# A change to a kernel

A Trainium2 kernel in Tile. Each change is traced through the code before it is run; then its result is given, and at the end why.

## The inputs

From the reference program:

~~~python
D_MODEL = 1024
BATCH = 1
SEQ = 1024
DEPTH = 1
DEC_BATCH = 8
DEC_SEQ = 1
PAST_LEN = 8192
PAGE_SIZE = 128
N_HEADS = 8
HEAD_DIM_K = 128
HEAD_DIM_V = 128
QK_DIM = N_HEADS * HEAD_DIM_K
V_DIM = N_HEADS * HEAD_DIM_V
QKV_DIM = 2 * QK_DIM + V_DIM
SHORT_CONV = 4
CHUNK = 64
CONF_DIM = D_MODEL // 2
CONF_CONV = 31
D_FF = 2816
FFN_CONV = 3
IN_COLS = QKV_DIM + V_DIM + 2 * N_HEADS + 2 * CONF_DIM + 2 * D_MODEL
NORM_EPS = 1e-6
kernel_name = "hybrid_gated_deltanet_conformer_convffn_step"
_first_inputs = setup_inputs
_narrow_inputs = setup_inputs
~~~

The reference program's inputs, by name, type and shape:

~~~text
x_prompt: float32 [1, 1024, 1024]
x_sample: float32 [8, 1, 1024]
state_delta: float32 [1, 8, 8, 128, 128]
state_qkv_conv: float32 [1, 8, 3, 3072]
state_conf_conv: float32 [1, 8, 30, 512]
state_ffn_conv: float32 [1, 8, 2, 5632]
norm_mix_w: float32 [1, 1024]
w_in: float32 [1, 1024, 7184]
conv_qkv_w: float32 [1, 4, 3072]
a_log: float32 [1, 8]
dt_bias: float32 [1, 8]
delta_norm_w: float32 [1, 128]
w_o_delta: float32 [1, 1024, 1024]
conf_conv_w: float32 [1, 31, 512]
conf_conv_b: float32 [1, 512]
conf_ln_w: float32 [1, 512]
conf_ln_b: float32 [1, 512]
w_o_conf: float32 [1, 512, 1024]
w_out: float32 [1, 1024, 1024]
norm_ffn_w: float32 [1, 1024]
w_up: float32 [1, 1024, 5632]
ffn_conv_w: float32 [1, 3, 5632]
ffn_conv_b: float32 [1, 5632]
w_down: float32 [1, 2816, 1024]
norm_final_w: float32 [1024]
~~~

## The kernel

This version passes the check below. Parts that the changes do not touch are left out, as marked.

~~~python
from contextlib import ExitStack
import numpy as np
import concourse.bass as bass
import concourse.tile as tile
from concourse import mybir
F32 = mybir.dt.float32
F32R = mybir.dt.float32r
I32 = mybir.dt.int32
AF = mybir.ActivationFunctionType
ALU = mybir.AluOpType
PSUM = bass.MemoryType.PSUM
DRAM = bass.MemoryType.DRAM
P = 128
D = 1024
KT = D // P
T = 1024
NB = 8
NT = T + NB
TH = 344
NTH = 3
NH = 8
NC = T // P
HB = 32
CONF = 512
CI = CONF // P
CW = 31
SC = 4
FF = 2816
NF = FF // P
FW = 3
EPS = 1e-6
Q = NT // 4
HB2 = 2 * Q
KH = KT // 2
FH = NF // 2
MAGIC = 1597463007.0
ZP = 3
QS = float(P) ** -0.5
C_ID = 0
C_TRI = 128
C_X0 = 256
C_MEAN = C_X0 + 256
C_N = C_MEAN + 128
C_MID = C_N
C_SUF = C_MID + 128
C_ALL = C_SUF + 128
IN_SHAPES = dict(
# ... lines 48 to 54 left out
OUT_SHAPES = dict(
# ... lines 56 to 58 left out
def body(tc, I, O):
    nc = tc.nc
    top = ExitStack()
    R = dict(reuse_waits="tile")
    def mul(out, a, b):
        nc.vector.tensor_tensor(out=out, in0=a, in1=b, op=ALU.mult)
    def add(out, a, b):
        nc.vector.tensor_tensor(out=out, in0=a, in1=b, op=ALU.add)
    def sub(out, a, b):
        nc.vector.tensor_tensor(out=out, in0=a, in1=b, op=ALU.subtract)
    def stt(out, a, s, b, op0, op1):
        nc.vector.scalar_tensor_tensor(out=out, in0=a, scalar=s, in1=b, op0=op0, op1=op1)
    def split(hi, lo, x):
        nc.scalar.copy(hi, x)
        sub(lo, x, hi.bitcast(F32))
    with top:
        top.enter_context(tc.manual_schedule(engines={mybir.EngineType.PE}))
        dram = top.enter_context(tc.tile_pool(name="dram", bufs=1, space=DRAM))
        cp = top.enter_context(tc.tile_pool(name="const", bufs=1, side="left", **R))
        wst, ast, mst = ExitStack(), ExitStack(), ExitStack()
        wp = wst.enter_context(tc.tile_pool(name="wp", bufs=2, side="left", **R))
        ap = ast.enter_context(tc.tile_pool(name="act", bufs=1, side="left", **R))
        mmp = mst.enter_context(tc.tile_pool(name="mmp", bufs=2, space=PSUM, **R))
        const = cp.tile([P, C_N], F32, name="const")
        ident = const[:, C_ID:C_ID + P]
        ones = cp.tile([P, P], F32, name="ones")
# ... lines 85 to 88 left out
        nrm = cp.tile([P, 3, KT], F32, name="nrm")
        th = [(t * TH, TH, TH if t < 2 else T - 2 * TH) for t in range(NTH)]
        def rsqrt(out, x, pool, shape, iters=3):
            t = pool.tile(shape, F32, tag="rs_t", name="rs_t")
            nc.vector.tensor_scalar(out=out.bitcast(I32), in0=x.bitcast(I32), scalar1=-0.5, scalar2=MAGIC,
                                    op0=ALU.mult, op1=ALU.add)
            for _ in range(iters):
                mul(t, out, out)
                stt(t, t, -0.5, x, ALU.mult, ALU.mult)
                stt(out, t, 1.5, out, ALU.add, ALU.mult)
# ... lines 99 to 114 left out
        def load_w(src, pool, htag="whi", ltag="wlo", bufs=3):
            kt = src.shape[1]
            hi = pool.tile([P, kt, P], F32R, tag=htag, name="whi", bufs=bufs)
            lo = pool.tile([P, kt, P], F32R, tag=ltag, name="wlo", bufs=bufs)
            return split_w(src, hi, lo)
        def split_w(src, hi, lo):
            kt = src.shape[1]
            for k in range(0, kt, 4):
                raw = wp.tile([P, 4, P], F32, tag="wraw", name="wraw")
                nc.sync.dma_start(raw, src[:, k:k + 4, :])
                nc.scalar.copy(hi[:, k:k + 4], raw)
                weng["e"].tensor_tensor(out=lo[:, k:k + 4], in0=raw, in1=hi[:, k:k + 4].bitcast(F32), op=ALU.subtract)
            return hi, lo
        def next_w():
            while wstate["i"] < wstate["n"] and len(wstate["ready"]) < 3:
                wstate["ready"].append(load_w(wlist[wstate["i"]], wp))
                wstate["i"] += 1
            return wstate["ready"].pop(0)
        bg = []
        def tick():
            for job in list(bg):
                if job["wait"] > 1:
                    job["wait"] -= 1
                    continue
                try:
                    job["wait"] = int(2 * (next(job["gen"]) or 1))
                except StopIteration:
                    job["done"] = True
                    bg.remove(job)
        def spawn(gen, wait=1):
            job = dict(gen=gen, wait=wait, done=False)
            bg.append(job)
            return job
        def finish(job):
            while not job["done"]:
                tick()
        def gemm(ps, w, rhs, kt, sel=None):
# ... lines 152 to 164 left out
        def mmtile():
            return mmp.tile([P, TH], F32, tag="mm", name="mm")
        cst = ExitStack()
        cf = cst.enter_context(tc.tile_pool(name="conf", bufs=1, side="left", **R))
        hhi = [ap.tile([P, KT, TH], F32R, tag=f"ahi{t}", name=f"hhi{t}") for t in range(NTH)]
        hlo = [ap.tile([P, KT, TH], F32R, tag=f"alo{t}", name=f"hlo{t}") for t in range(NTH)]
        def hrhs(t):
            return (lambda k: hhi[t][:, k, :]), (lambda k: hlo[t][:, k, :])
        def col_rsqrt_g(pool, ps1, ps2, acc, w, scale, wait=4, urgent=False):
# ... lines 174 to 176 left out
            r = pool.tile([P, nj], F32, tag="nrm_r", name="nrm_r", bufs=2)
            x = pool.tile([P, nj], F32, tag="nrm_x", name="nrm_x", bufs=2)
# ... lines 179 to 195 left out
        cqw = cp.tile([P, NH, 3, SC], F32, name="cqw")
        ccw = cp.tile([P, CI, CW], F32, name="ccw")
        ccv = cp.tile([P, 3, CI], F32, name="ccv")
        dnw = cp.tile([P, 1], F32, name="dnw")
        bab = cp.tile([16, 1], F32, name="bab")
        alog = cp.tile([P, NH], F32, name="alog")
        d_gc = dram.tile([2, NH * NC, P], F32, name="d_gc")
        d_dec = dram.tile([2, NB, NH], F32, name="d_dec")
        d_og = dram.tile([NH, P, T], F32, name="d_og")
        d_c = dram.tile([CI, P, T], F32, name="d_c")
        d_ga = dram.tile([KT, P, NT], F32, name="d_ga")
        d_gb = dram.tile([KT, P, NT], F32, name="d_gb")
        d_ch = dram.tile([CI, P, NT], F32, name="d_ch")
        d_vn = dram.tile([NH, NB, P], F32, name="d_vn")
        d_x1 = dram.tile([KT, P, NT], F32, name="d_x1")
        d_y = dram.tile([NF, P, NT], F32, name="d_y")
        hs = ExitStack()
        dp = hs.enter_context(tc.tile_pool(name="dp", bufs=1, side="right", **R))
        zdec = dp.tile([P, NH, NB], F32, name="zdec")
        cdec = dp.tile([P, CI, NB], F32, name="cdec")
        bdec = dp.tile([P, NB, NH], F32, name="bdec")
        adec = dp.tile([P, NB, NH], F32, name="adec")
        od = dp.tile([P, NH, NB], F32, name="od")
        ogd = dp.tile([P, NH, NB], F32, name="ogd")
        sgp = hs.enter_context(tc.tile_pool(name="sgp", bufs=4, side="right", **R))
        hstk = ExitStack()
        flags = dict()
        Xs = []
        hp = hstk.enter_context(tc.tile_pool(name="hp", bufs=1, side="right", **R))
        pst = hs.enter_context(tc.tile_pool(name="pst", bufs=3, space=PSUM, **R))
        psc = hs.enter_context(tc.tile_pool(name="psc", bufs=1, space=PSUM, **R))
        qpo = hp.tile([P, 24, SC - 1], F32, name="qpo")
        cpo = cf.tile([P, CI, CW - 1], F32, name="cpo")
        tt = hp.tile([P, NC, P], F32, name="tt")
        nc.gpsimd.memset(tt, 0.0)
        def trp():
            return pst.tile([P, 512], F32, tag="tr", name="tr")
        def load_x(t, between={}):
            t0 = t * TH
            slots = ((hp, "vs", 1), (hp, "am", 2), (hp, "vb", 1), (hp, "oo", 1)), \
                ((hp, "vT", 1), (hp, "ab", 1), (hp, "gr", 1), (hp, "Sb", 1)), \
                ((hp, "zT", 1), (hp, "am", 2), (hp, "pt", 2), (hp, "kt", 1))
            xs_ = [p.tile([P, 2, TH], F32, tag=g, name="xt", bufs=b) for p, g, b in slots[t]]
            for k in range(0, KT, 2):
                nc.sync.dma_start(xs_[k // 2], I["xT"][k:k + 2, :, t0:t0 + TH].rearrange("k p t -> p k t"))
                if k in between:
                    between[k]()
            return [xs_[k // 2][:, k % 2, :] for k in range(KT)]
        def apply1(t, xk, rb, pk=()):
            for k in range(KT):
                stt(xk[k], xk[k], nrm[:, 0, k:k + 1], rb, ALU.mult, ALU.mult)
                nc.scalar.copy(hhi[t][:, k, :], xk[k])
            for k in range(KT):
                ins = (nc.gpsimd if k in pk else nc.vector).tensor_tensor(
                    out=hlo[t][:, k, :], in0=xk[k], in1=hhi[t][:, k, :].bitcast(F32), op=ALU.subtract)
            return ins
        last = {}
        def norm1(t, xk, acc, wait):
            if wait:
                yield wait
            rb = yield from col_rsqrt_g(hp, trp, trp, acc, TH, 1.0 / D, 4, True)
            last[t] = apply1(t, xk, rb, () if t == 1 else (2, 4, 6))
        w0, w1, w2 = [[wp.tile([P, KT, P], F32R, tag=g, name=g, bufs=3) for g in ("whi", "wlo")] for _ in range(3)]
        raw0 = [wp.tile([P, 4, P], F32, tag="wraw", name="wraw") for _ in range(2)]
        raw1 = cf.tile([P, KT, P], F32, tag="cacc", name="raw1")
        raw2 = hp.tile([P, KT, P], F32, tag="kT", name="raw2", bufs=2)
        acc1, acc2 = [hp.tile([P, 2, TH], F32, tag="kT", name="accs", bufs=2)[:, i, :] for i in range(2)]
        acc0 = hp.tile([P, TH], F32, tag="xs", name="acc0")
        sqt = [hp.tile([P, TH], F32, tag="raw", name="sq", bufs=2) for _ in range(2)]
        qs = [hp.tile([P, 2, TH], F32, tag="qT", name="sq", bufs=2) for _ in range(2)]
        sqt += [qs[0][:, 0, :], qs[0][:, 1, :], qs[1][:, 0, :]]
        acc1b = qs[1][:, 1, :]
        def raw_load(i):
            return lambda: nc.sync.dma_start(raw0[i], wlist[0][:, 4 * i:4 * i + 4, :])
        def sq_add(acc, x, first, eng=nc.gpsimd):
            if first:
                nc.scalar.activation(acc, x, AF.Square)
                return
            sq = sqt.pop(0)
            sqt.append(sq)
            nc.scalar.activation(sq, x, AF.Square)
            eng.tensor_tensor(out=acc, in0=acc, in1=sq, op=ALU.add)
        def split_h(w, raw, i):
            split(w[0][:, 4 * i:4 * i + 4], w[1][:, 4 * i:4 * i + 4], raw)
        with tc.manual_schedule(engines={mybir.EngineType.DVE, mybir.EngineType.Activation}):
            dmy = hp.tile([P, 1], F32, tag="fx", name="dmy")
# ... lines 282 to 311 left out
        NG = NH * NC
        bcol = hp.tile([P, NH, NC], F32, name="bcol")
        gcc = hp.tile([P, NH, NC], F32, name="gcc")
        gam = hp.tile([P, NH, NC], F32, name="gam")
        eg = hp.tile([P, NH, NC], F32, name="eg")
        gl = hp.tile([P, NH, NC], F32, name="gl")
        def tiles3(todo):
            for t in range(NTH):
                for w, ev in todo:
                    ps = mmtile()
                    gemm(ps, w, hrhs(t), KT)
                    ev(t, ps, *th[t])
        def first_tiles(evs):
            rb0 = hp.tile([P, TH], F32, tag="zs", name="rb0")
            ws = []
            nj = {}
            def norm0():
                rb = yield from col_rsqrt_g(hp, trp, trp, acc0, TH, 1.0 / D, 4, True)
                nc.scalar.copy(rb0, rb)
            def renorm0():
                yield 6
                with tc.issue_after(last[2].ins):
                    apply1(0, x0, rb0, (2, 4, 6))
# ... lines 335 to 374 left out
        def beta_alpha(bas):
            scr = hp.tile([P, T], F32, tag="vs", name="scr")
            used = dict(n=0)
            cum = hp.tile([P, 2, P], F32, tag="kt", name="cum")
            nc.sync.dma_start(cum.rearrange("p a b -> p (a b)"), I["const"][:, C_N:C_ALL])
            mid, suf = cum[:, 0], cum[:, 1]
            def carve(*sh):
                n = int(np.prod(sh))
                o, used["n"] = used["n"], used["n"] + n
                v = scr[:, o:o + n]
                return v.rearrange("p (c e) -> p c e", e=sh[-1]) if len(sh) > 1 else v
# ... lines 386 to 443 left out
        def qkv_tile(h, j, dst, sq):
            w = cqw[:, h, j, :]
            raws = []
            def ev(t, ps, t0, n, npr):
                raw = hp.tile([P, SC - 1 + TH], F32, tag="raw", name="raw", bufs=2)
# ... lines 449 to 463 left out
        def z_tile(h, dst):
            def ev(t, ps, t0, n, npr):
                nc.scalar.activation(dst[:, t0:t0 + npr], ps[:, 0:npr], AF.Silu)
                if t == 2:
                    nc.scalar.activation(zdec[:, h, :], ps[:, npr:n], AF.Silu)
            tiles3([(next_w(), ev)])
        def glu_tiles(i):
            u = cf.tile([P, CW - 1 + T], F32, tag="u", name="u")
            stc = cf.tile([P, NB, CW], F32, tag="stc", name="stc")
# ... lines 473 to 475 left out
            def ev_b(t, ps, t0, n, npr, rb=None):
                sbs[t] = cf.tile([P, TH], F32, tag="sb", name="sb")
                if rb is not None:
                    mul(sbs[t], ps, rb)
                    ps = sbs[t]
                nc.scalar.activation(sbs[t], ps, AF.Tanh, scale=0.5)
                if rb is None:
                    nc.gpsimd.tensor_scalar(out=sbs[t], in0=sbs[t], scalar1=0.5, scalar2=0.5, op0=ALU.mult, op1=ALU.add)
            def ev_a(t, ps, t0, n, npr, rb=None):
                if rb is not None:
                    stt(sbs[t], sbs[t], 1.0, rb, ALU.add, ALU.mult)
                    stt(u[:, CW - 1 + t0:CW - 1 + t0 + npr], ps[:, 0:npr], 0.5, sbs[t][:, 0:npr], ALU.mult, ALU.mult)
                    return
                mul(u[:, CW - 1 + t0:CW - 1 + t0 + npr], ps[:, 0:npr], sbs[t][:, 0:npr])
                if t == 2:
                    mul(stc[:, :, CW - 1], ps[:, npr:n], sbs[t][:, npr:n])
# ... lines 492 to 497 left out
        def conf_conv(i, u, stc):
            nc.sync.dma_start(O["cs"][i], stc)
            acc = cf.tile([P, T], F32, tag="cacc", name="cacc")
# ... lines 501 to 511 left out
        CP = NT // 4
        def conf_norm():
            for q in range(4):
                t0 = q * CP
                c = cf.tile([P, CI, CP], F32, tag="u", name="c")
                scr = cf.tile([P, 3, CP], F32, tag="cacc", name="cscr")
# ... lines 518 to 540 left out
        def gate_ev(dst):
            def ev(t, ps, t0, n, npr):
                sg = sgp.tile([P, TH], F32, tag="sg", name="sg")
                nc.scalar.activation(sg, ps, AF.Tanh, scale=0.5)
                nc.scalar.dma_start(dst[:, t0:t0 + n], sg)
            return ev
        def gate(dst):
            tiles3([(next_w(), gate_ev(dst))])
        cs = [slice(c * P, (c + 1) * P) for c in range(NC)]
        def flip(src):
            ty = hp.tile([P, T], F32, tag="ty", name="ty")
            d_t = dram.tile([P, T], F32, tag="d_t", name="d_t", bufs=2)
            nc.vector.transpose(out=ty, in_=src.rearrange("p (c b r) -> p b c r", b=4, r=HB))
            nc.gpsimd.dma_start(d_t, ty)
            tv = hp.tile([P, T], F32, tag="ty", name="tv")
            dv = d_t.rearrange("(a r) (b x) -> b r a x", r=HB, b=4)
            for b in range(4):
                nc.gpsimd.dma_start(tv[HB * b:HB * (b + 1)].rearrange("p (a x) -> p a x", a=4), dv[b])
            return tv.rearrange("p (a c s) -> p c a s", a=4, c=NC)
        def turn(src):
            for half in range(2):
                g = trp()
                gv = g.rearrange("p (c i) -> p c i", i=P)
                for i in range(4):
                    nc.tensor.transpose(gv[:, i, :], src[:, cs[half * 4 + i]], ident)
                yield half, gv
        def sumsq(src, ss, h):
            if h in (0, NH - 1):
                for half, gv in turn(src):
                    for i in range(4):
                        c = half * 4 + i
                        jk = hp.tile([P, P], F32, tag="jk", name="jk")
# ... lines 573 to 577 left out
            for c in range(NC):
                jk = hp.tile([P, P], F32, tag="jk", name="jk")
                nc.scalar.activation(jk.rearrange("p (a s) -> p a s", a=4), tv[:, c], AF.Square,
                                     accum_out=ss[:, c:c + 1])
        def delta_a(X):
# ... lines 583 to 587 left out
            d_a = dram.tile([4, NC, HB, HB], F32, tag="d_a", name="d_a", bufs=2)
            d_x = dram.tile([HB, 4, NC, HB], F32, tag="d_x", name="d_x", bufs=2)
            gr = hp.tile([P, NC, P], F32, tag="gr", name="gr")
# ... lines 591 to 593 left out
            am = hp.tile([P, NC, P], F32, tag="am", name="am", bufs=2)
# ... lines 595 to 598 left out
            pt = hp.tile([P, NC, P], F32, tag="pt", name="pt", bufs=2)
# ... lines 600 to 603 left out
            ss = hp.tile([P, NC], F32, tag="ss", name="ss")
            for half in range(2):
# ... lines 606 to 610 left out
                for i in range(4):
                    c = half * 4 + i
                    jk = hp.tile([P, P], F32, tag="jk", name="jk")
# ... lines 614 to 617 left out
            rk = hp.tile([P, NC], F32, tag="rk", name="rk")
            sc = hp.tile([P, 4, NC], F32, tag="sc", name="sc", bufs=2)
# ... lines 620 to 633 left out
            ab = hp.tile([P, HB, HB], F32, tag="ab", name="ab")
# ... lines 635 to 637 left out
            xx = hp.tile([P, HB, 8], F32, tag="xx", name="xx")
            nc.gpsimd.tensor_copy(xx.rearrange("p i s -> p (i s)"), X0c)
            yield 4
            tmp = hp.tile([P, HB, 8], F32, tag="xt", name="xt")
# ... lines 642 to 648 left out
            xr = hp.tile([P, 8, HB], F32, tag="xt", name="xr")
# ... lines 650 to 652 left out
            dt = hp.tile([P, NC, HB], F32, tag="dt", name="dt")
# ... lines 654 to 658 left out
        def delta_q(X):
# ... lines 660 to 664 left out
            gr2 = hp.tile([P, NC, P], F32, tag="gr", name="gr2")
# ... lines 666 to 676 left out
            ss = hp.tile([P, NC], F32, tag="ss", name="ss")
# ... lines 678 to 681 left out
        def delta_b(X):
# ... lines 683 to 687 left out
            kt = hp.tile([P, NC, P], F32, tag="kt", name="kt")
            vs = hp.tile([P, NC, P], F32, tag="vs", name="vs")
# ... lines 690 to 712 left out
            zs = hp.tile([P, NC, HB], F32, tag="zs", name="zs")
            xs = hp.tile([P, NC, HB], F32, tag="xs", name="xs")
# ... lines 715 to 722 left out
            yield 2
            tp_ = trp()
            tv = tp_[:, 0:256].rearrange("p (c i) -> p c i", i=HB)
            for c in range(NC):
                for e in ev:
                    nc.tensor.matmul(tv[e, c, :], xs[e, c, :], zs[e, c, :], start=True, stop=True)
            with tc.high_priority():
                for e, o in zip(ev, odd):
                    nc.scalar.copy(tt[e, :, o], tv[e])
            yield 2
            t1p = trp()
            t1v = t1p.rearrange("p (c i) -> p c i", i=64)
            z2p = trp()
            z2v = z2p.rearrange("p (c i) -> p c i", i=64)
            for c in range(NC):
                nc.tensor.transpose(t1v[0:64, c, :], tt[0:64, c, 0:64], ident[0:64, 0:64])
            for c in range(NC):
                nc.tensor.matmul(z2v[0:64, c, :], am[64:128, c, 0:64], tt[64:128, c, 64:128], start=True, stop=True)
            t1 = hp.tile([64, NC, 64], F32, tag="zs", name="t1")
            z2 = hp.tile([64, NC, 64], F32, tag="xs", name="z2")
            with tc.high_priority():
                nc.scalar.copy(t1, t1v[0:64])
                nc.scalar.activation(z2, z2v[0:64], AF.Copy, scale=-1.0)
            yield 2
            t2p = trp()
            t2v = t2p.rearrange("p (c i) -> p c i", i=64)
            for c in range(NC):
                nc.tensor.matmul(t2v[0:64, c, :], t1[:, c, :], z2[:, c, :], start=True, stop=True)
            with tc.high_priority():
                nc.scalar.copy(tt[0:64, :, 64:128], t2v[0:64])
            X["merged"] = True
            yield 2
            while h > 0 and not Xs[h - 1].get("free"):
                yield
            S = None
            oo = hp.tile([P, NC, P], F32, tag="oo", name="oo")
            ms = hp.tile([P, NC], F32, tag="ms", name="ms", bufs=2)
            for c in range(NC):
                if c > 0:
                    pk = psc.tile([P, P], F32, tag="ch", name="pk")
                    nc.tensor.matmul(pk, kT[:, cs[c]], S, start=True, stop=True)
                    with tc.high_priority():
                        stt(vs[:, c, :], pk, nc1g[:, c:c + 1], vs[:, c, :], ALU.mult, ALU.add)
                    yield 1.5
                pv = psc.tile([P, P], F32, tag="ch", name="pv")
                nc.tensor.matmul(pv, tt[:, c, :], vs[:, c, :], start=True, stop=True)
                vn = hp.tile([P, P], F32, tag="vn", name="vn", bufs=2)
                with tc.high_priority():
                    nc.scalar.copy(vn, pv)
                po = psc.tile([P, P], F32, tag="o", name="po")
                if c > 0:
                    nc.tensor.matmul(po, qT[:, cs[c]], S, start=True, stop=False)
                yield 1
                psS = psc.tile([P, P], F32, tag="S", name="psS")
                nc.tensor.matmul(psS, kt[:, c, :], vn, start=True, stop=True)
                Sn = hp.tile([P, P], F32, tag="S", name="S", bufs=2)
                with tc.high_priority():
                    if c > 0:
                        stt(Sn, S, gl[:, h, c:c + 1], psS, ALU.mult, ALU.add)
                    else:
                        nc.vector.tensor_copy(Sn, psS)
                nc.tensor.matmul(po, pt[:, c, :], vn, start=c == 0, stop=True)
                S = Sn
                nc.scalar.activation(oo[:, c, :], po, AF.Square, accum_out=ms[:, c:c + 1])
                nc.scalar.copy(oo[:, c, :], po)
                yield 1.5 if c else 2
            nc.sync.dma_start(O["dp"][:, h, :], S)
            X.update(oo=oo, ms=ms, chained=True)
            X["fin"] = spawn(delta_c(X))
        def delta_c(X):
            h, oo, ms, rqs = X["h"], X["oo"], X["ms"], X["sc"][3]
            while h == NH - 1 and oglo[h] is None:
                yield
            f = hp.tile([P, NC], F32, tag="f", name="f", bufs=2)
            x = hp.tile([P, NC], F32, tag="fx", name="fx")
            stt(x, ms, 1.0 / P, rqs, ALU.mult, ALU.add)
            rsqrt(f, x, hp, [P, NC])
            yield 6
            while "zT" not in X:
                yield
            zT = X["zT"]
# ... lines 804 to 806 left out
            if 0 < h < NH - 1:
# ... lines 808 to 810 left out
                yield 4
                zv = zT.rearrange("p (c b r) -> p b c r", b=4, r=HB)
                for b in range(4):
                    stt(zv[:, b], tv[:, :, b], dnw, zv[:, b], ALU.mult, ALU.mult)
# ... lines 815 to 818 left out
            for qr in range(4):
                g = trp()[:, 0:256]
                gv = g.rearrange("p (c i) -> p c i", i=P)
                for i in range(2):
                    c = qr * 2 + i
                    nc.tensor.transpose(gv[:, i, :], oo[:, c, :], ident)
                og = oo[:, 2 * qr:2 * qr + 2, :].rearrange("p c i -> p (c i)")
                sl = slice(256 * qr, 256 * qr + 256)
                stt(og, g, dnw, zT[:, sl], ALU.mult, ALU.mult)
                if h == NH - 1:
# ... lines 829 to 833 left out
        def decode(h, sq_):
            nc.sync.dma_start(O["qs"][h], sq_)
            Sb = hp.tile([P, NB, P], F32, tag="Sb", name="Sb")
            nc.sync.dma_start(Sb, I["sdel"][h])
            qd = hp.tile([P, 3, NB], F32, tag="qd", name="qd")
            pr = hp.tile([P, 3, NB, SC], F32, tag="prd", name="prd")
            for j in range(3):
                mul(pr[:, j], sq_[:, j], cqw[:, h, j, :].unsqueeze(1).to_broadcast([P, NB, SC]))
            nc.vector.tensor_reduce(out=qd, in_=pr, op=ALU.add, axis=mybir.AxisListType.X)
            nc.scalar.activation(qd, qd, AF.Silu)
            kq = hp.tile([P, 2, NB], F32, tag="kq", name="kq")
            s2 = hp.tile([P, 2, NB], F32, tag="s2", name="s2")
            r = hp.tile([P, 16], F32, tag="rd", name="rd")
            nc.scalar.activation(s2, qd[:, 0:2, :], AF.Square)
            yield 8
            ps = trp()
            nc.tensor.matmul(ps[:, 0:16], ones, s2.rearrange("p a b -> p (a b)"), start=True, stop=True)
            x = hp.tile([P, 16], F32, tag="xd", name="xd")
            nc.vector.tensor_scalar(out=x, in0=ps[:, 0:16], scalar1=EPS, scalar2=None, op0=ALU.add)
            rsqrt(r, x, hp, [P, 16])
            mul(kq[:, 0], qd[:, 1, :], r[:, NB:16])
            stt(kq[:, 1], qd[:, 0, :], QS, r[:, 0:NB], ALU.mult, ALU.mult)
            dk = hp.tile([P, NB], F32, tag="dk", name="dk")
            mul(dk, kq[:, 0], kq[:, 1])
            yield 10
            ps = trp()
            nc.tensor.matmul(ps[:, 0:NB], ones, dk, start=True, stop=True)
            up = ps[:, 16:32].rearrange("p (b j) -> p b j", j=2)
            for b in range(NB):
                yield
                nc.tensor.matmul(up[:, b, :], Sb[:, b, :], kq[:, :, b], start=True, stop=True)
            vn = hp.tile([P, NB], F32, tag="vnd", name="vnd")
            t2 = hp.tile([P, NB], F32, tag="t2d", name="t2d")
            mul(vn, up[:, :, 0], adec[:, :, h])
            sub(vn, qd[:, 2, :], vn)
            mul(vn, vn, bdec[:, :, h])
            mul(t2, up[:, :, 1], adec[:, :, h])
            mul(od[:, h, :], ps[:, 0:NB], vn)
            add(od[:, h, :], od[:, h, :], t2)
            yield 4
            vp = trp()
            nc.tensor.transpose(vp[0:NB, 0:P], vn, ident)
            vr = hp.tile([NB, P], F32, tag="ol", name="vr")
            nc.scalar.copy(vr, vp[0:NB, 0:P])
            nc.sync.dma_start(d_vn[h], vr)
            vb = hp.tile([P, NB, P], F32, tag="vb", name="vb")
            nc.sync.dma_start(vb.rearrange("p h v -> p (h v)"),
                              d_vn[h].rearrange("h v -> (h v)").unsqueeze(0).broadcast_to([P, NB * P]))
            yield 14
            for b in range(NB):
                yield
                nc.scalar.activation(vb[:, b, :], vb[:, b, :], AF.Copy, scale=kq[:, 0, b:b + 1])
                stt(Sb[:, b, :], Sb[:, b, :], adec[:, b, h:h + 1], vb[:, b, :], ALU.mult, ALU.add)
            nc.sync.dma_start(O["ds"][h], Sb)
            Xs[h]["dec"] = True
        def decode_end():
            X = Xs[NH - 1]
            while not ("dec" in X and "merged" in X and "zd" in X):
                yield
            so = hp.tile([P, NH, NB], F32, tag="xx", name="so")
            nc.scalar.activation(so, od, AF.Square)
            yield 3
            ps3 = trp()
            nc.tensor.matmul(ps3[:, 0:64], ones, so.rearrange("p a b -> p (a b)"), start=True, stop=True)
            x2 = hp.tile([P, 64], F32, tag="xt", name="x2")
            r2 = hp.tile([P, NH, NB], F32, tag="dt", name="r2")
            nc.vector.tensor_scalar(out=x2, in0=ps3[:, 0:64], scalar1=1.0 / P, scalar2=EPS, op0=ALU.mult, op1=ALU.add)
            rsqrt(r2.rearrange("p a b -> p (a b)"), x2, hp, [P, 64])
            mul(od, od, r2)
            stt(ogd, od, dnw, zdec, ALU.mult, ALU.mult)
            flags["ogd"] = True
        oghi, oglo = [None] * NH, [None] * NH
        def og_split(h):
            for o in (0, 512):
                v = oglo[h][:, o:o + 512]
                nc.scalar.copy(oghi[h][:, o:o + 512], v.bitcast(F32))
                sub(v, v.bitcast(F32), oghi[h][:, o:o + 512].bitcast(F32))
        def og_load():
            slots = (("Sb", "vb"), ("kT", "am"), ("qT", "pt"), ("gr", "ab"), ("am", "vT"), ("kt", "vs"), ("tt", "kT"),
                     ("qT", "pt"))
            X, W = Xs[NH - 1], Xs[NH - 2]
            ready = (lambda: "dec" in X, lambda: "chained" in W, lambda: "chained" in W,
                     lambda: "qdone" in X and "dt" in X, lambda: "merged" in X) + (lambda: "chained" in X,) * 3
            for h in range(NH):
                while not ready[h]():
                    yield
                for i, og in enumerate((oghi, oglo)):
                    g = slots[h][i]
                    og[h] = hp.tile([P, NT], F32R, tag=g, name="og", bufs=dict(kT=2, qT=2, pt=2, am=2).get(g, 1))
# ... lines 923 to 925 left out
                if h > 0:
                    og_split(h - 1)
            while "ogd" not in flags:
                yield
            for h in range(NH):
# ... lines 931 to 933 left out
        def chain_b():
            for h in range(NH):
                while len(Xs) <= h:
                    yield
                yield from delta_b(Xs[h])
        def wait_x(h, key):
            while h >= 0 and key not in Xs[h]:
                tick()
        gdst = [d[m] for d in (d_ga, d_gb) for m in range(KT)]
        def z_next(h):
            wait_x(h - 1, "done")
            zT = hp.tile([P, T], F32, tag="zT", name="zT")
            z_tile(h, zT)
            Xs[h]["zT"] = zT
        conv = None
        bas = hp.tile([16, NT], F32, tag="pt", name="bas", bufs=2)
        def ev_ba(t, ps, t0, n, npr, rb=None):
            d, src = bas[:, t0:t0 + n], ps[0:16, :]
            if rb is not None:
                mul(d, src, rb[0:16])
                src = d
            nc.scalar.activation(d, src, AF.Identity, bias=bab)
            if t == NTH - 1:
                jb.append(spawn(beta_alpha(bas)))
        for h in range(NH):
# ... lines 959 to 970 left out
            sq_ = hp.tile([P, 3, NB, SC], F32, tag="stq", name="stq", bufs=2)
            nc.sync.dma_start(sq_, I["sqkv"][h])
            wait_x(h - 2, "chained")
            kT = hp.tile([P, T], F32, tag="kT", name="kT", bufs=2)
            qkv_tile(h, 1, kT, sq_)
            X = dict(h=h, kT=kT)
            ja = spawn(delta_a(X))
            wait_x(h - 2, "chained")
            qT = hp.tile([P, T], F32, tag="qT", name="qT", bufs=2)
# ... lines 980 to 982 left out
            vT = hp.tile([P, T], F32, tag="vT", name="vT")
            qkv_tile(h, 2, vT, sq_)
            X["vT"] = vT
            spawn(delta_q(X))
            Xs.append(X)
            spawn(decode(h, sq_))
        nc.sync.dma_start(O["qp"], qpo)
# ... lines 990 to 993 left out
        def conf_tail():
            while not conv["done"]:
                yield
            yield from conf_norm()
# ... lines 998 to 1006 left out
        def mview(i, b, k, sl):
            return mt[i, b][k // 2][:, k % 2, sl]
        c0st = ExitStack()
        chi, clo = [None] * NTH, [None] * NTH
        def split_c(t):
            for k in range(CI):
                split(chi[t][k], clo[t][k], clo[t][k].bitcast(F32))
        def load_c0():
            pool = c0st.enter_context(tc.tile_pool(name="c0", bufs=1, side="left", **R))
            for v, nm in ((chi, "chi"), (clo, "clo")):
                ct = pool.tile([P, CI, TH], F32R, name=nm)
                v[0] = [ct[:, k, :] for k in range(CI)]
            nc.sync.dma_start(ct.bitcast(F32), d_ch[:, :, 0:TH].rearrange("i p t -> p i t"))
            split_c(0)
        def load_c(t):
            for v, og in ((chi, oghi), (clo, oglo)):
                v[t] = [og[k][:, 0:TH] for k in range(CI * (t - 1), CI * t)]
            for k in range(CI):
                nc.sync.dma_start(clo[t][k].bitcast(F32), d_ch[k, :, t * TH:(t + 1) * TH])
        for m in range(KT):
            w = next_w()
            for t, (t0, n, npr) in enumerate(th):
                sa = sgp.tile([P, TH], F32, tag="sg", name="sga")
# ... lines 1030 to 1039 left out
            if m == KT - 2:
# ... lines 1041 to 1043 left out
                mp1 = wst.enter_context(tc.tile_pool(name="mrg1", bufs=1, side="left", **R))
                mp0 = m0st.enter_context(tc.tile_pool(name="mrg0", bufs=1, side="left", **R))
                for i, v in ((0, "h"), (1, "l")):
                    mt[i, 1] = [mp1.tile([P, 2, HB2], F32R, tag=f"m{v}{k}", name=f"m{v}1") for k in range(KH)]
                    mt[i, 0] = [mp0.tile([P, 2, HB2], F32R, tag=f"m{v}{k}", name=f"m{v}0") for k in range(KH)]
                load_c0()
        sas = (("raw", 2), ("zs", 1), ("raw", 2), ("xs", 1))
        for m in range(KT):
            w = next_w()
            for t, (t0, n, npr) in enumerate(th):
                sg = sgp.tile([P, TH], F32, tag="sg", name="sgb")
                nc.sync.dma_start(sg, d_gb[m, :, t0:t0 + TH])
                g, bufs = sas[(NTH * m + t) % 4]
                sa = hp.tile([P, TH], F32, tag=g, name="sa", bufs=bufs)
# ... lines 1058 to 1074 left out
        tp0 = fst.enter_context(tc.tile_pool(name="tp0", bufs=1, side="right", **R))
        tmpp = fst.enter_context(tc.tile_pool(name="tmpp", bufs=1, side="right", **R))
        xp1 = nst.enter_context(tc.tile_pool(name="xp1", bufs=1, side="right", **R))
        nsp = nst.enter_context(tc.tile_pool(name="nsp", bufs=1, side="right", **R))
        xst = ExitStack()
        xp0 = xst.enter_context(tc.tile_pool(name="xp0", bufs=1, side="right", **R))
        pwst = ExitStack()
        pw = pwst.enter_context(tc.tile_pool(name="pw", bufs=3, space=PSUM, **R))
        psn2 = pst2.enter_context(tc.tile_pool(name="psn2", bufs=1, space=PSUM, **R))
        xpool = [xp0, xp1]
        ORD = (("a11", "b11"), ("s2", "t2"), ("a12", "b21"), ("s3", "t3"), ("s1", "t1"), ("a22", "t4"), ("s4", "n22"))
        mk = {}
        def slot(b, v, nm, n, w, name):
            if b == 0:
                return tp0.tile([P, n, w], F32R, tag=f"{v}_{nm}", name=name)
            i = [o for _, o in ORD].index(nm)
            if i < 3:
                return wp.tile([P, n, w], F32R, tag="whi" if v == "h" else "wlo", name=name, bufs=3)
            return mp1.tile([P, n, w], F32R, tag=f"m{v}{i - 3}", name=name)
        That, Tlot = [{}, {}], [{}, {}]
        X = [None] * 2
        nacc = {}
        def norm_ps():
            v = psn2.tile([P, 2, 512], F32, tag="nrm", name="nrm_b").rearrange("p a b -> p (a b)")
            return (lambda: v[:, 640:645]), (lambda: v)
        def sq_acc(pool, t, src, m, w):
            if m == 0:
                nacc[t] = pool.tile([P, w], F32, tag="nacc", name="nacc", bufs=1)
                nc.scalar.activation(nacc[t], src, AF.Square)
            else:
                sq = pool.tile([P, w], F32, tag="nsq", name="nsq", bufs=2)
                nc.scalar.activation(sq, src, AF.Square)
                add(nacc[t], nacc[t], sq)
        def combos(b, apply):
            x = X[b]
            def put(nm, k2, hi_src, scale, lo_fn):
                if k2 == 0:
                    That[b][nm] = slot(b, "h", nm, KH, Q, f"h_{nm}")
                    Tlot[b][nm] = slot(b, "l", nm, KH, Q, f"l_{nm}")
                h, l = [v[b][nm][:, 2 * k2:2 * k2 + 2, :] for v in (That, Tlot)]
                if scale is None:
                    nc.scalar.copy(h, hi_src)
                    sub(l, hi_src, h.bitcast(F32))
                else:
                    nc.scalar.activation(h, hi_src, AF.Copy, scale=scale)
                    stt(l, hi_src, scale, h.bitcast(F32), ALU.mult, ALU.subtract)
# ... lines 1121 to 1130 left out
            for k2 in range(2):
                apply((KH + 2 * k2, KH + 2 * k2 + 1))
                sub(q[0, 0, k2], q[0, 1, k2], q[0, 0, k2])
                t2.append(tmpp.tile([P, 2, Q], F32, tag="ttmp", name="t2", bufs=2))
# ... lines 1135 to 1152 left out
        def norm2(b):
            yield 3
            p1, p2 = norm_ps()
            rb = yield from col_rsqrt_g(nsp, p1, p2, nacc[b], HB2, 1.0 / D)
            def apply(ks):
                for k in ks:
                    stt(X[b][:, k, :], X[b][:, k, :], nrm[:, 1, k:k + 1], rb, ALU.mult, ALU.mult)
            yield from combos(b, apply)
        wo = {}
        def load_wo(i):
            if i < 2 * KT:
                wo[i] = load_w(I["wout"][i % KT], wp)
# ... lines 1165 to 1170 left out
        def raw_tile(n, name):
            rawn["i"] += 1
            if rawn["i"] % 5 < 2:
                return wp.tile([P, n, P], F32, tag="wraw", name=name)
            return up_.tile([P, n, P], F32, tag="raw", name=name, bufs=3)
        def get_raw(f):
            if f > NF:
                return
            for nm, i, h in (("a11", 1, 0), ("a21", 0, 0), ("a22", 0, 1), ("a12", 1, 1)):
                r = raw_tile(KH, "raw")
                nc.sync.dma_start(r, I["wup"][2 * (f % NF) + i][:, KH * h:KH * h + KH, :])
                raws[f, nm] = r
        def get_sum(f, nm):
            if (f, nm) not in sums:
                s_ = up_.tile([P, KH, P], F32, tag=nm, name=nm, bufs=1)
                x, y = dict(s1=("a21", "a22"), s3=("a11", "a21"), s2=("s1", "a11"), s4=("s2", "a12"))[nm]
                add(s_, (raws.get((f, x)) if x[0] == "a" else sums[f, x]), raws[f, y])
                sums[f, nm] = s_
            return sums[f, nm]
        def get_wq(f, j):
# ... lines 1191 to 1199 left out
            h = up_.tile([P, KH, P], F32R, tag="uhi", name="uhi", bufs=7)
            l = up_.tile([P, KH, P], F32R, tag="ulo", name="ulo", bufs=7)
# ... lines 1202 to 1205 left out
        for b in range(2):
            X[b] = xpool[b].tile([P, KT, HB2], F32, name=f"x{b}")
            for m in range(KT):
# ... lines 1209 to 1220 left out
                ps = pw.tile([P, 2, 512], F32, tag="mm", name="mm")
# ... lines 1222 to 1229 left out
                if b == 1 and m == KT - 5:
                    finish(n2j[0])
                    xst.close()
                    up_ = ust.enter_context(tc.tile_pool(name="upw", bufs=1, side="left", **R))
# ... lines 1234 to 1237 left out
        def prod(f, j, z, bs, start, stop):
            wh, wl = wq[f, j]
            nm = ORD[j][1]
            for b in bs:
                n = 0
                for k in range(KH):
                    for w, r in ((wh, That), (wl, That), (wh, Tlot)):
                        nc.tensor.matmul(z[:, b, 0:Q], w[:, k, :], r[b][nm][:, k, :], start=start and n == 0,
                                         stop=n == 3 * KH - 1, skip_group_check=True)
                        n += 1
                        if n % 4 == 0:
                            tick()
        get_raw(1)
        pt_ = tmpp
        def small(f):
            return [pt_.tile([P, 2, Q], F32, tag=g, name=g, bufs=1) for g in ("p1s", "u2", "u3")]
        alt = dict(i=0, pool=None)
        def ptile():
            alt["i"] += 1
            if alt["pool"] is not None and alt["i"] % 4 == 0:
                return alt["pool"].tile([P, 2, 512], F32, tag="mm", name="mm")
            return pw.tile([P, 2, 512], F32, tag="mm", name="mm")
        fp_ = None
        def views(raw):
            return raw[:, FW - 1:FW - 1 + NT].rearrange("p (b h c) -> p b h c", b=2, h=2)
        class Tile_:
            pass
        def begin(f):
            u = Tile_()
            u.f, u.x, u.y, u.z, u.o = f, ptile(), ptile(), ptile(), 0
            u.p1s, u.u2, u.u3 = small(f)
            return u
        def outs(u):
            u.rg = fp_.tile([P, FW - 1 + NT], F32, tag="rg", name="rg")
            u.rv = fp_.tile([P, FW - 1 + NT], F32, tag="rv", name="rv")
            nc.gpsimd.memset(u.rg[:, 0:FW - 1], 0.0)
            nc.gpsimd.memset(u.rv[:, 0:FW - 1], 0.0)
            u.vg, u.vv = views(u.rg), views(u.rv)
        halo = {}
        def outs_half(u, b):
            for i, v, w in ((0, "rg", "vg"), (1, "rv", "vv")):
                r = tmpp.tile([P, FW - 1 + HB2], F32, tag=f"{v}h", name=v)
                if b == 0:
                    nc.gpsimd.memset(r[:, 0:FW - 1], 0.0)
                    halo[i] = tmpp.tile([P, FW - 1], F32, tag=f"halo{i}", name="halo")
                else:
                    nc.gpsimd.tensor_copy(r[:, 0:FW - 1], halo[i])
                setattr(u, v, r)
                setattr(u, w, r[:, FW - 1:].rearrange("p (b h c) -> p b h c", b=1, h=2))
            u.o = -b
        def e_p1(u, so, s):
            nc.scalar.copy(u.p1s[:, s, :], u.x[:, s, 0:Q])
        def e_u2(u, so, s):
            sub(u.u2[:, s, :], u.y[:, s, 0:Q], u.p1s[:, s, :])
        def e_c11(u, so, s):
            nc.scalar.copy(u.vv[:, so, 0, :], u.x[:, s, 0:Q])
        def e_u3(u, so, s):
            sub(u.u3[:, s, :], u.y[:, s, 0:Q], u.p1s[:, s, :])
        def e_c22(u, so, s):
            add(u.vg[:, so, 1, :], u.z[:, s, 0:Q], u.u3[:, s, :])
        def e_c21(u, so, s):
            sub(u.vg[:, so, 0, :], u.y[:, s, 0:Q], u.p1s[:, s, :])
        def e_c12(u, so, s):
            stt(u.vv[:, so, 1, :], u.z[:, s, 0:Q], -1.0, u.u2[:, s, :], ALU.mult, ALU.subtract)
        EV = (e_p1, e_u2, e_c11, e_u3, e_c22, e_c21, e_c12)
        DST = ("x", "y", "x", "y", "z", "y", "z")
        FIRST = (True, True, False, False, True, False, False)
        LAST = (False, False, True, False, False, True, True)
        def stage(u, j, bs, ev=True):
            prod(u.f, j, getattr(u, DST[j]), bs, FIRST[j], LAST[j])
            if ev:
                with tc.high_priority():
                    EV[j](u, slice(u.o + bs[0], u.o + bs[-1] + 1), slice(bs[0], bs[-1] + 1))
        def taps(i, raw, acc, n, last=True):
            nc.scalar.activation(acc, raw[:, FW - 1:FW - 1 + n], AF.Identity, bias=cfb[:, i:i + 1], scale=cfw[:, i, 2:3])
            for j in (1, 0):
                stt(acc, raw[:, j:j + n], cfw[:, i, j:j + 1], acc, ALU.mult, ALU.add)
            if last:
                nc.gpsimd.tensor_copy(fpo[:, i, :], raw[:, n:n + FW - 1])
                nc.scalar.copy(stf[:, i, :, FW - 1], raw[:, FW - 1 + n:FW - 1 + n + NB])
            else:
                nc.gpsimd.tensor_copy(halo[i], raw[:, n:n + FW - 1])
        def activate(u, t0=0, t1=T):
            f, n = u.f % NF, t1 - t0
            ag = fp_.tile([P, NT], F32, tag="ag", name="ag")[:, 0:n]
            av = fp_.tile([P, NT], F32, tag="av", name="av", bufs=2)[:, 0:n]
            taps(2 * f, u.rg, ag, n, t1 == T)
            nc.scalar.activation(ag, ag, AF.Silu)
            taps(2 * f + 1, u.rv, av, n, t1 == T)
            mul(av, av, ag)
            nc.sync.dma_start(d_y[f, :, t0:t1], av)
# ... lines 1329 to 1345 left out
        alt["pool"] = pwst.enter_context(tc.tile_pool(name="pw2", bufs=1, space=PSUM, **R))
        alt["i"] = 3
        fp_ = fst.enter_context(tc.tile_pool(name="ffn", bufs=1, side="right", **R))
        stf = fp_.tile([P, 2 * NF, NB, FW], F32, name="stf")
        cfw = fp_.tile([P, 2 * NF, FW], F32, name="cfw")
        cfb = fp_.tile([P, 2 * NF], F32, name="cfb")
        fpo = fp_.tile([P, 2 * NF, FW - 1], F32, name="fpo")
# ... lines 1353 to 1366 left out
        slots = [(b, nm) for b in range(2) for _, nm in ORD]
        yt, wdt = {}, {}
        def load_y(t, c):
            b, nm = slots[(8 * t + c) % 14]
            n = min(3, NF - 3 * c)
            yh, yl = slot(b, "h", nm, n, TH, "yh"), slot(b, "l", nm, n, TH, "yl")
            raw = yl.bitcast(F32)
            nc.sync.dma_start(raw, d_y[3 * c:3 * c + n, :, t * TH:(t + 1) * TH].rearrange("f p t -> p f t"))
            nc.scalar.copy(yh, raw)
            sub(yl, raw, yh.bitcast(F32))
            yt[t, c] = (yh, yl)
        LAG = 3
# ... lines 1379 to 1386 left out
        def load_d():
            if not wseq:
                return
            t, m, c = wseq.pop(0)
            n = min(KH, NF - KH * c)
            raw = raw_tile(n, "draw")
            nc.sync.dma_start(raw, I["wdn"][m][:, KH * c:KH * c + n, :])
            wh = up_.tile([P, n, P], F32R, tag="uhi", name="wdh", bufs=7)
            wl = up_.tile([P, n, P], F32R, tag="ulo", name="wdl", bufs=7)
            split(wh, wl, raw)
            wdt[t, m, c] = (wh, wl)
# ... lines 1398 to 1415 left out
        def decode():
            nc.sync.dma_start(O["fp"], fpo)
            nc.sync.dma_start(O["fs"], stf)
            pr = fp_.tile([P, 2 * NF, NB, FW], F32, tag="rg", name="fpr")
            mul(pr, stf, cfw.unsqueeze(2).to_broadcast([P, 2 * NF, NB, FW]))
            dacc = fp_.tile([P, 2 * NF, NB], F32, tag="ag", name="dacc")
            nc.vector.tensor_reduce(out=dacc, in_=pr, op=ALU.add, axis=mybir.AxisListType.X)
            add(dacc, dacc, cfb.unsqueeze(2).to_broadcast([P, 2 * NF, NB]))
            dv = dacc.rearrange("p (f g) b -> p f g b", g=2)
            yd = fp_.tile([P, NF, NB], F32, tag="rv", name="yd")
            nc.scalar.activation(yd, dv[:, :, 0, :], AF.Silu)
            mul(yd, yd, dv[:, :, 1, :])
            nc.sync.dma_start(d_y[:, :, T:NT].rearrange("f p b -> p f b"), yd)
        pwst.close()
        mm2 = fst.enter_context(tc.tile_pool(name="mm2", bufs=6, space=PSUM, **R))
        psn3 = fst.enter_context(tc.tile_pool(name="psn3", bufs=1, space=PSUM, **R))
        XN = (("av", 2), ("av", 2), ("ag", 1), ("rv", 1), ("rg", 1))
        xn = {}
        def xn_(t, m):
            i = 3 * t + m // 3
            if (t, m // 3) not in xn:
                tag, bufs = XN[i % 5]
                xn[t, m // 3] = fp_.tile([P, 3, TH], F32, tag=tag, name="xn", bufs=bufs)
            return xn[t, m // 3][:, m % 3, :]
        def sq_acc2(t, src, m):
            if m == 0:
                nacc[t] = tmpp.tile([P, TH], F32, tag="p1s", name="nacc", bufs=1)
                nc.scalar.activation(nacc[t], src, AF.Square)
            else:
                sq = tmpp.tile([P, TH], F32, tag=("u2", "u3")[m % 2], name="nsq", bufs=1)
                nc.scalar.activation(sq, src, AF.Square)
                add(nacc[t], nacc[t], sq)
        def final(t):
            t0, n, _ = th[t]
            yield 1
            v = psn3.tile([P, 2, 512], F32, tag="nrm", name="nrm_b")
            rb = yield from col_rsqrt_g(tmpp, lambda: v[:, 1, 0:3], lambda: v[:, 0, :], nacc[t], TH, 1.0 / D, 2)
            for m in range(KT):
                stt(xn_(t, m), xn_(t, m), nrm[:, 2, m:m + 1], rb, ALU.mult, ALU.mult)
                nc.sync.dma_start(O["y"][m, :, t0:t0 + n], xn_(t, m))
                if t < 2:
                    yield 0.5
        chain, fj = {}, None
        for i, (t, m, h) in enumerate(seq):
            t0 = t * TH
            if h == 0:
                chain[t, m] = mm2.tile([P, TH], F32, tag="mm", name="mm")
            if h == 1:
                xs = tmpp.tile([P, TH], F32, tag="ttmp", name="xs", bufs=2)
# ... lines 1465 to 1517 left out
    def tiles(w):
        k, m = w.shape
        return np.ascontiguousarray(w.reshape(k // P, P, m // P, P).transpose(2, 1, 0, 3))
    def chan(v):
        return np.moveaxis(v.reshape(v.shape[:-1] + (-1, P)), -1, 0)
# ... lines 1523 to 1525 left out
    up = a["w_up"][0].reshape(D, 2, NF, P).transpose(0, 2, 1, 3).reshape(D, 2 * FF)
    def pair(v):
        return v.reshape(v.shape[:-1] + (2, NF, P)).swapaxes(-3, -2).reshape(v.shape)
    def pad(v):
        return np.concatenate([v, np.zeros(v.shape[:-1] + (1,), np.float32)], -1)
# ... lines 1531 to 1553 left out
    def rows(v):
        return np.moveaxis(v, 0, -1)
    def unpair(v):
        return v.reshape(v.shape[:-1] + (NF, 2, P)).swapaxes(-3, -2).reshape(v.shape)
    def pstate(v):
        x = v.transpose(2, 1, 0)
        return x.reshape(1, 1, x.shape[0], -1)
    def sstate(v):
        x = v[:, :, :, 1:].transpose(2, 3, 1, 0)
        return x.reshape(1, x.shape[0], x.shape[1], -1)
# ... lines 1564 to 1574 left out
def kernel(**inputs):
    import concourse.bacc as _bacc
    from concourse.bass_utils import run_bass_kernel_spmd as _run
    arrays = _layout(inputs)
    nc = _bacc.Bacc("TRN2", target_bir_lowering=False, num_devices=1)
    ins = {k: nc.dram_tensor("in_" + k, a.shape, F32, kind="ExternalInput").ap() for k, a in arrays.items()}
    outs = {k: nc.dram_tensor("out_" + k, s, F32, kind="ExternalOutput").ap() for k, s in OUT_SHAPES.items()}
    with tile.TileContext(nc) as tc:
        body(tc, ins, outs)
    r = _run(nc, [{"in_" + k: a for k, a in arrays.items()}], core_ids=[0])
    return _unlayout({k: r.results[0]["out_" + k] for k in OUT_SHAPES})
~~~

## The check

Each version is built for the chip and then run in the instruction-level simulator with its race detector on. The run must end, and the outputs must be finite and agree with the reference within bounds. A version can fail by a data race, a semaphore race, a deadlock, NaN or inf, wrong values, a read of memory that it has not written, or a refusal by the build. The simulator fills memory that was never written with NaN and refuses most reads of bytes that still belong to an earlier tile. Tile gives a tile its slot at its first write; tiles of one tag take their slots in the order in which the code first writes them, while other ready work may be reordered; a deadlock over slots is found when the kernel is built.

## Change 1, to the kernel above

~~~diff
--- before.py
+++ after.py
@@ -833,6 +833,8 @@
             X["free"] = X["done"] = True
         def decode(h, sq_):
             nc.sync.dma_start(O["qs"][h], sq_)
+            while h > 0 and "dec" not in Xs[h - 1]:
+                yield
             Sb = hp.tile([P, NB, P], F32, tag="Sb", name="Sb")
             nc.sync.dma_start(Sb, I["sdel"][h])
             qd = hp.tile([P, 3, NB], F32, tag="qd", name="qd")
@@ -841,34 +843,46 @@
                 mul(pr[:, j], sq_[:, j], cqw[:, h, j, :].unsqueeze(1).to_broadcast([P, NB, SC]))
             nc.vector.tensor_reduce(out=qd, in_=pr, op=ALU.add, axis=mybir.AxisListType.X)
             nc.scalar.activation(qd, qd, AF.Silu)
-            kq = hp.tile([P, 2, NB], F32, tag="kq", name="kq")
-            s2 = hp.tile([P, 2, NB], F32, tag="s2", name="s2")
+            s2 = hp.tile([P, 3, NB], F32, tag="s2", name="s2")
             r = hp.tile([P, 16], F32, tag="rd", name="rd")
-            nc.scalar.activation(s2, qd[:, 0:2, :], AF.Square)
+            nc.scalar.activation(s2[:, 0:2], qd[:, 0:2, :], AF.Square)
+            mul(s2[:, 2], qd[:, 0, :], qd[:, 1, :])
             yield 8
+            kw = hp.tile([P, 4, P], F32, tag="vb", name="kw")
+            kqz = kw[:, 0:2].rearrange("p a (b j) -> p (a b) j", j=HB)
+            nc.gpsimd.memset(kw[:, 0:2], 0.0)
+            kq = kqz.rearrange("p b j -> p j b")
             ps = trp()
-            nc.tensor.matmul(ps[:, 0:16], ones, s2.rearrange("p a b -> p (a b)"), start=True, stop=True)
+            nc.tensor.matmul(ps[:, 0:24], ones, s2.rearrange("p a b -> p (a b)"), start=True, stop=True)
             x = hp.tile([P, 16], F32, tag="xd", name="xd")
             nc.vector.tensor_scalar(out=x, in0=ps[:, 0:16], scalar1=EPS, scalar2=None, op0=ALU.add)
             rsqrt(r, x, hp, [P, 16])
             mul(kq[:, 0], qd[:, 1, :], r[:, NB:16])
             stt(kq[:, 1], qd[:, 0, :], QS, r[:, 0:NB], ALU.mult, ALU.mult)
             dk = hp.tile([P, NB], F32, tag="dk", name="dk")
-            mul(dk, kq[:, 0], kq[:, 1])
+            mul(dk, r[:, NB:16], r[:, 0:NB])
+            stt(dk, ps[:, 16:24], QS, dk, ALU.mult, ALU.mult)
             yield 10
             ps = trp()
-            nc.tensor.matmul(ps[:, 0:NB], ones, dk, start=True, stop=True)
-            up = ps[:, 16:32].rearrange("p (b j) -> p b j", j=2)
+            uv = ps[:, 0:2 * P].rearrange("p (a v) -> p a v", v=P)
             for b in range(NB):
-                yield
-                nc.tensor.matmul(up[:, b, :], Sb[:, b, :], kq[:, :, b], start=True, stop=True)
+                g = slice(HB * (b % 4), HB * (b % 4) + HB)
+                nc.tensor.matmul(uv[g, b // 4, :], kqz[:, b, :], Sb[:, b, :], start=True, stop=True,
+                                 skip_group_check=True)
+            us = kw[:, 2:4]
+            nc.scalar.copy(us, uv)
+            yield 4
+            ps = trp()
+            for a in range(2):
+                nc.tensor.matmul(ps[:, 8 * a:8 * a + 8], us[:, a, :], ident.rearrange("p (g x) -> p g x", x=HB)[:, :, 0:2], start=True, stop=True)
+            up = ps[:, 0:16].rearrange("p (b j) -> p b j", j=2)
             vn = hp.tile([P, NB], F32, tag="vnd", name="vnd")
             t2 = hp.tile([P, NB], F32, tag="t2d", name="t2d")
             mul(vn, up[:, :, 0], adec[:, :, h])
             sub(vn, qd[:, 2, :], vn)
             mul(vn, vn, bdec[:, :, h])
             mul(t2, up[:, :, 1], adec[:, :, h])
-            mul(od[:, h, :], ps[:, 0:NB], vn)
+            mul(od[:, h, :], dk, vn)
             add(od[:, h, :], od[:, h, :], t2)
             yield 4
             vp = trp()
~~~

### Trace

1. Diff in order, facts only.
 - Hunk 1: `decode` gets a Python loop, `while h > 0 and "dec" not in Xs[h - 1]: yield`, after the store of `sq_` and before `Sb`.
 - Hunk 2a: tag "kq" goes; `s2` becomes [P, 3, NB], with its third row the product of q and k.
 - Hunk 2b: `kw = hp.tile([P, 4, P], F32, tag="vb", name="kw")`; `kqz` and `kq` become views of `kw[:, 0:2]`, which is zeroed by GpSimd.
 - Hunk 2c: the ones-matmul covers 24 columns; `dk` comes from `r` and `ps[:, 16:24]`.
 - Hunk 2d: eight matmuls with `kqz[:, b, :]` stationary and `Sb[:, b, :]` moving write `uv`; `us = kw[:, 2:4]` takes a copy; two matmuls against columns of `ident` give `up`.
 - Hunk 2e: `od` is formed from `dk`. The lines from `vp = trp()` on are outside the hunks and unchanged.

2. Hunk 1. Can the Python loop spin for ever? `Xs.append(X)` comes before `spawn(decode(h, sq_))`, so `Xs[h - 1]` exists. For h = 0 the loop is skipped; for h = 1 it yields until job 0 runs `Xs[h]["dec"] = True`; for h = 7 it waits for job 6. Every yield inside job h-1 is a count, so `tick()` always advances it. The tracing loop ends, provided ticks continue; the main-loop lines 959 to 970 are left out. In emitted code, decodes do not interleave, so `Sb`, `vb` and the other tags are taken one head at a time.

3. The `sq_` tiles have two buffers, and decode h may now read its own later. `sq_` for h = 2 takes slot 0 again and needs the reads by decode 0 released. Whether decode 0 is always emitted before that depends on job pacing and on left-out lines; this stays undecided and is not rested on.

4. Shapes of `kw`. It has 4 × 128 × 4 = 2048 bytes per partition; `vb` has 8 × 128 × 4 = 4096. The tag already has the larger size, so no space is added. `kw[:, 0:2]` as "p a (b j) -> p (a b) j" with j = 32 gives 8 blocks of 32: block b starts at element 32b, and the a step of 128 equals 4 × 32, so the merge is exact. `kq[:, 0]` is elements 0, 32, ..., 224, and `kq[:, 1]` is 1, 33, ..., 225. The memset writes all 256 first, so the other 30 columns of each block are zero rather than unwritten.

5. Values. `ps[:, 0:8]` is the sum of q squared, 8:16 of k squared, 16:24 of q times k. `r[:, 0:8]` serves q and `r[:, 8:16]` serves k, as in the unchanged lines. `dk` = QS × (q·k) × r_k × r_q, which equals the sum formerly taken over kq[0] × kq[1]. The `stt` has one PSUM tensor input, so the one-PSUM-input rule for VectorE holds.

6. Matmuls into `uv`. For b = 0, g = 0:32 and row 0; b = 3: 96:128, row 0; b = 4: 0:32, row 1; b = 7: 96:128, row 1. Each has 32 stationary columns, K = 128, N = 128, and starts on a legal column tile. The bank holds 256 fp32 columns of 512. Matmul b = 4 has `start=True` in the quadrant of b = 0: does that damage row 0? The Trainium skill's PSUM page says the first-matmul flag clears bits and not data, and nothing accumulates here. All 128 partitions of `uv` are written before `nc.scalar.copy(us, uv)`.

7. Turning back. `us[:, a, :]` has partitions 32g + x and columns v; the moving operand selects columns 32g + x, x in 0:2, of the identity, 8 columns. Output v, 2g + x lands at `ps[:, 8a + 2g + x]`. With b = 4a + g, `up[:, b, j]` is column 2b + j = 8a + 2g + j. For b = 5, j = 1: a = 1, g = 1, column 11 both ways. The arithmetic is sound.

8. Now the lifetime of `kw`, tag "vb". Pool `hp` is made with `bufs=1`, and neither `kw` nor `vb` gives its own count, so both share one slot. After the hunk, unchanged:
 `vb = hp.tile([P, NB, P], F32, tag="vb", name="vb")`
 then a DMA into `vb` from `d_vn[h]`, then for each b
 `nc.scalar.activation(vb[:, b, :], vb[:, b, :], AF.Copy, scale=kq[:, 0, b:b+1])`.
 Is `kq` still the separate tile there? No: it was rebound to `kqz.rearrange("p b j -> p j b")`, a view of `kw`, and no printed line copies it elsewhere.

9. Following the waits for h = 0. `kw` takes the single "vb" slot at the memset (an earlier `xt` tile of `load_x` held it first). `vb` gets its slot at its first write, the DMA, which needs `kw` released. The release of `kw` depends on all its accessors. Those include the eight activations reading `kq[:, 0, 0]` to `kq[:, 0, 7]`. Activation b = 0 reads `vb[:, 0, :]`, which that very DMA must fill. So DMA waits on release of `kw`, release waits on the activations, and the activations wait on the DMA. No schedule breaks this: all edges lie within one head, and priorities do not alter them.

10. Could the early release come at the second `tile()` call instead, turning this into a stale read of `kq`? The slot moves at the first write and a release waits for every accessor, so the later reads of `kw` are counted; the circle stands. Were it released early, element 0 of the slot would hold `vb` data, which is a failure too.

11. Remaining: `decode_end` and `og_load` use "vb" only after "dec", and so lie behind the same point. The dropped yield in the b loop affects pacing only.

12. Weighing: the mathematics and operand rules of the new matmuls close. The "vb" slot circle is certain for head 0 and is met while slots are being assigned, before any simulation; the `sq_` question is only possible. The expected result is a deadlock over the single "vb" slot, found at build.

Verdict before the run: it deadlocks (chance of passing: 4 in 100).

### Result

The version deadlocked.

~~~text
DeadlockException: Deadlock detected!
Tile nrm_x_11069 (needed by I-11070, InstMemset from kernel.py::179) is waiting for a slot of tag 'nrm_x' (without tag= or offset=, a tile's tag is its name) of pool 'conf' (bufs=2); all of that tag's slots are held by nrm_x_10132, nrm_x_10602.
Tile Sb_2225 (needed by I-2226, InstDMACopy from kernel.py::839) is waiting for a slot of tag 'Sb' (without tag= or offset=, a tile's tag is its name) of pool 'hp' (bufs=1); all of that tag's slots are held by Sb_1181.
Tile u_4697 (needed by I-4700, InstMemset from kernel.py::474) is waiting for a slot of tag 'u' (without tag= or offset=, a tile's tag is its name) of pool 'conf' (bufs=1); all of that tag's slots are held by u_2386.
Tile vb_1691 (needed by I-1692, InstDMACopy from kernel.py::894) is waiting for a slot of tag 'vb' (without tag= or offset=, a tile's tag is its name) of pool 'hp' (bufs=1); all of that tag's slots are held by kw_1338.
Tile stc_4698 (needed by I-4699, InstDMACopy from kernel.py::473) is waiting for a slot of tag 'stc' (without tag= or offset=, a tile's tag is its name) of pool 'conf' (bufs=1); all of that tag's slots are held by stc_2387.
Tile whi_2400 (needed by I-2404, InstTensorCopy from kernel.py::125) is waiting for a slot of tag 'whi' (without tag= or offset=, a tile's tag is its name) of pool 'wp' (bufs=3); all of that tag's slots are held by whi_1821, whi_1978, whi_2390.
Tile wraw_2709 (needed by I-2710, InstDMACopy from kernel.py::124) is waiting for a slot of tag 'wraw' (without tag= or offset=, a tile's tag is its name) of pool 'wp' (bufs=2); all of that tag's slots are held by wraw_2402, wraw_2406.
Tile stq_5270 (needed by I-5271, InstDMACopy from kernel.py::986) is waiting for a slot of tag 'stq' (without tag= or offset=, a tile's tag is its name) of pool 'hp' (bufs=2); all of that tag's slots are held by stq_2860, stq_4086.
[cut]
~~~

## Trying a fix

Steps 8 and 9 found this fault: vb_1691, needed by the DMA I-1692 at line 894, waits for the one "vb" slot that kw_1338 holds. A repair must let the late scales outlive `kw` elsewhere; a small tile keeps the shared slot.

~~~diff
--- before.py
+++ after.py
@@ -858,4 +858,6 @@
             nc.vector.tensor_scalar(out=x, in0=ps[:, 0:16], scalar1=EPS, scalar2=None, op0=ALU.add)
             rsqrt(r, x, hp, [P, 16])
+            kc = hp.tile([P, NB], F32, tag="kq", name="kc")
+            mul(kc, qd[:, 1, :], r[:, NB:16])
             mul(kq[:, 0], qd[:, 1, :], r[:, NB:16])
             stt(kq[:, 1], qd[:, 0, :], QS, r[:, 0:NB], ALU.mult, ALU.mult)
@@ -897,5 +899,5 @@
             for b in range(NB):
                 yield
-                nc.scalar.activation(vb[:, b, :], vb[:, b, :], AF.Copy, scale=kq[:, 0, b:b + 1])
+                nc.scalar.activation(vb[:, b, :], vb[:, b, :], AF.Copy, scale=kc[:, b:b + 1])
                 stt(Sb[:, b, :], Sb[:, b, :], adec[:, b, h:h + 1], vb[:, b, :], ALU.mult, ALU.add)
             nc.sync.dma_start(O["ds"][h], Sb)
~~~

The last readers of `kw` become the two matmuls on `us`, which come before the DMA into `vb`, so the slot passes on. `kc` holds the same product, and its 32 bytes with the 96 of `s2` equal the 128 that `kq` and `s2` took before the change. The slots "vb" and "kq" then follow the head order. The remaining risk is a hidden wait on `sq_` or a fault in the new matmuls, which have not yet been simulated. Chance of passing: 82 in 100.

The patched version passed the check.

The run confirms that the circle over the one "vb" slot is gone and that the new matmuls agree with the reference in the simulator; the patched version was not run on a chip. The patch cures the fault for the check. It gives up the removal of tag "kq" and computes that product twice. The "must" before the patch is too strict: a slot for `kw` apart from that of `vb` would also break the circle, where SBUF has room for it. The printed lines show no second place to mend.

## Why change 1 failed

The rule is Tile's: a one-buffer slot frees only after every access of its tile, so that tile must not have a read that itself needs the tag's next tile to be filled. The messages of the build agree with it. In the original kernel the scale read was protected by the separate "kq" tile, which did not share the "vb" slot.

On a chip. The build stops while the instructions are being ordered, so no program exists and nothing reaches a chip.

The trace in hindsight. Steps 8 and 9 decided it, and the passing run bears them out.

Step 2 is false in "Every yield inside job h-1 is a count": for h-1 above 0 that job also holds the new conditional `yield`. The bare `yield` of the one `for b` loop that keeps it is no exception, since `tick()` takes it as 1. The end of the waiting follows by induction from job 0, left-out lines aside.

Step 11 is false in "`decode_end` and `og_load` use "vb"": `decode_end` itself names the `hp` tags "xx", "xt" and "dt"; of the two only `og_load` names "vb".

Step 3 rested on left-out pacing; the waiting `stq_5270` does not show a separate fault, and the patched version keeps the loop of hunk 1 and passed.

To carry over. When a change turns a small tile into a view of a scratch tile in a one-buffer tag, list every later read through the old name, and check that none needs the tag's next tile to be filled first.
